# A change to a kernel

A Trainium2 kernel in raw Bass. Each change is traced through the code before it is run; then its result is given, and at the end why.

## The inputs

From the reference program:

~~~python
D_MODEL = 2048
BATCH = 1
SEQ = 128
DEPTH = 1
DEC_BATCH = 1
DEC_SEQ = 128
PAST_LEN = 128
GRID_W = 64
H_A = 8
DK_A = 128
DV_A = 128
CONV_K = 3
CHUNK = 64
H_B = 8
DQK_B = 64
DV_B = 2 * DQK_B
Q_BLOCK = 128
ROPE_BASE = 10000.0
N_GROUPS = 4
E_PER_GROUP = 8
N_EXPERTS = N_GROUPS * E_PER_GROUP
TOP_K = 2
D_FF_E = D_MODEL // 4
EPS = 1e-6
QKV_A = 2 * H_A * DK_A + H_A * DV_A
IN_SIZES = (QKV_A, H_A * DV_A, 2 * H_A, 2 * H_A, H_B * 2 * DQK_B, H_B * 2 * DQK_B, H_B * DV_B, 2 * D_MODEL)
N_IN = QKV_A + H_A * DV_A + 4 * H_A + 2 * H_B * 2 * DQK_B + H_B * DV_B + 2 * D_MODEL
F32 = jnp.float32
kernel_name = 'hybrid_deltanet_diffattn_hmoe_dit_step'
~~~

The reference program's inputs, by name, type and shape:

~~~text
x_prompt: float32 [1, 128, 2048]
x_sample: float32 [1, 128, 2048]
c: float32 [1, 2048]
state_delta: float32 [1, 1, 2, 8, 128, 128]
cache_k: float32 [1, 1, 8, 128, 128]
cache_v: float32 [1, 1, 8, 128, 128]
c_ctx: float32 [2048]
w_ada: float32 [1, 2048, 12288]
b_ada: float32 [1, 12288]
norm_mix: float32 [1, 2048]
norm_ffn: float32 [1, 2048]
w_in: float32 [1, 2048, 11296]
conv_a: float32 [1, 3, 3072]
a_log: float32 [1, 2, 8]
dt_bias: float32 [1, 2, 8]
onorm_a: float32 [1, 128]
lam: float32 [1, 4, 64]
subln_b: float32 [1, 128]
w_up_a: float32 [1, 1024, 2048]
w_up_b: float32 [1, 1024, 2048]
w_o: float32 [1, 2048, 2048]
w_rg: float32 [1, 2048, 4]
b_rg: float32 [1, 4]
w_re: float32 [1, 2048, 32]
b_re: float32 [1, 32]
w_e_gate: float32 [1, 32, 2048, 512]
w_e_up: float32 [1, 32, 2048, 512]
w_e_down: float32 [1, 32, 512, 2048]
norm_final: float32 [2048]
~~~

## The kernel

This version passes the check below. Parts that the changes do not touch are left out, as marked.

~~~python
from contextlib import ExitStack
import numpy as np
import concourse.bass as bass
from concourse import mybir
F32 = mybir.dt.float32
F32R = mybir.dt.float32r
I32 = mybir.dt.int32
ALU = mybir.AluOpType
ACT = mybir.ActivationFunctionType
AX = mybir.AxisListType.X
P = 128
NP = 2
D = 2048
KT = D // P
H = 8
HD = H * P
GW = 64
NG, EG = 4, 8
NE = NG * EG
FF = 512
EPS = 1e-6
LAM_INIT = 0.2
SLOTS = 8
SW = 2048
CAP = 64
PAIRS = NE // 2
MAX_SLABS = NP * P // CAP
LEVELS = 7
QKV_A = 3 * HD
R_IN = 4
R_BG = R_IN + 7
BG_ADA = [3, 3, 4, 4, 2, 2, 5, 5]
R_END = R_BG + 24
R_UPA, R_UPB, R_O, R_MOE = R_END, R_END + 2, R_END + 4, R_END + 8
HW = SW // 2
UNITS = 96
def unit_of(u):
    return u // 12, u % 12 < 4, u % 12 - (0 if u % 12 < 4 else 4)
C_ID, C_ONE, C_U, C_SU, C_IOTA, C_SEL, C_COS, C_SIN, C_TIE, C_THR, C_SEL2 = (
    0, 128, 256, 512, 640, 704, 960, 1024, 1088, 1096, 1099)
C_N = 1104
A_CONV, A_GATE, A_QB, A_OBT, A_OAT, A_TMP, A_N = 0, 6144, 8192, 14336, 16384, 18432, 24324
# ... lines 43 to 68 left out
        lo, hi = (i // s) % 2 == 0, (i // s) % 2 == 1
# ... lines 70 to 72 left out
def program(nc, x_prompt, x_sample, c, state_delta, cache_k, cache_v, c_ctx, w_ada, b_ada, norm_mix, norm_ffn,
# ... lines 74 to 77 left out
    with ctx:
        sb = lambda name, *shape, dt=F32: ctx.enter_context(nc.sbuf_tensor(name, [P, *shape], dt))
        sem = lambda name: ctx.enter_context(nc.semaphore(name))
        ring = sb("ring", SLOTS, SW)
        hT = sb("hT", KT, NP * P)
        with nc.sbuf_tensor("w_hi", [P, 2, 1024], F32R) as w_hi, nc.sbuf_tensor("w_lo", [P, 2, 1024], F32R) as w_lo:
            pass
        gate_rows = sb("gate_rows", 2, D)
        cst = sb("cst", C_N)
        with nc.sbuf_tensor("arena_start", [P, A_OBT], F32), \
                nc.sbuf_tensor("hT_hi", [P, KT, NP * P], F32R) as hT_hi, \
                nc.sbuf_tensor("hT_lo", [P, KT, NP * P], F32R) as hT_lo:
            pass
        arena = sb("arena", A_N)
        silu_cT = sb("silu_cT", KT, 32)
        cT = sb("cT", NP, KT)
# ... lines 94 to 97 left out
        w_ba = sb("w_ba", KT, 32)
        w_rt = sb("w_rt", KT, NG + NE)
        alog = sb("alog", 16)
        dtb = sb("dtb", 16)
        lamv = sb("lamv", 4, 64)
        onorm = sb("onorm", P)
        subln = sb("subln", P)
        b_rt = sb("b_rt", NG + NE)
        eps = sb("eps", 1)
        ba = sb("ba", NP, 32)
# ... lines 108 to 113 left out
        lam_t = sb("lam_t", 8)
# ... lines 115 to 118 left out
        ps = ctx.enter_context(nc.psum_tensor("ps", [P, 8, 512], F32))
        ident = cst[:, C_ID:C_ID + P]
        ones = cst[:, C_ONE:C_ONE + P]
        U = [cst[:, C_U + d * P:C_U + (d + 1) * P] for d in range(2)]
# ... lines 123 to 125 left out
        def ar(at, n):
            return arena[:, at:at + n]
        def heads(ap):
            return ap.rearrange("p (h d) -> p h d", d=P)
        def per_head(ap, n=P):
            return ap.unsqueeze(2).to_broadcast([P, ap.shape[1], n])
        def over_heads(ap, m=H):
            return ap.unsqueeze(1).to_broadcast([P, m, ap.shape[1]])
        def banks(a, n):
            return ps[:, a:a + n, :].rearrange("p b n -> p (b n)")
# ... lines 136 to 142 left out
        obT = ar(A_OBT, 2048).rearrange("p (h t) -> p h t", t=NP * P)
        oaT = ar(A_OAT, 2048).rearrange("p (h t) -> p h t", t=NP * P)
        slot_full = [sem(f"slot_full{j}") for j in range(SLOTS)]
        slot_used = [sem(f"slot_used{j}") for j in range(SLOTS)]
        round_done = slot_used[SLOTS - 1]
        boot_in = sem("boot_in")
        small_in = sem("small_in")
# ... lines 150 to 165 left out
        hi_w = sem("hi_w")
        lo_w = sem("lo_w")
        even_used = sem("even_used")
        ba_done = sem("ba_done")
        ba_saved = sem("ba_saved")
# ... lines 171 to 173 left out
        dve_step = sem("dve_step")
# ... lines 175 to 177 left out
        bag_dve = sem("bag_dve")
# ... lines 179 to 233 left out
        dl_oTs = sem("dl_oTs")
        bg_saved = sem("bg_saved")
        bg_turned = sem("bg_turned")
        bg_kept = sem("bg_kept")
        gm_ready = sem("gm_ready")
        up_done = sem("up_done")
        up_saved = sem("up_saved")
        mix_T = sem("mix_T")
        mix_Ts = sem("mix_Ts")
        gt_in = sem("gt_in")
        gt_done = sem("gt_done")
        gt_saved = sem("gt_saved")
        x_saved = sem("x_saved")
        x_in = sem("x_in")
        h2_T = sem("h2_T")
        h2_saved = sem("h2_saved")
        rt_done = sem("rt_done")
# ... lines 251 to 286 left out
        M_, V_, O_, K_ = (heads(ar(A_TMP + n * 1024, 1024)) for n in range(4))
        lvl = ar(A_TMP + 4096, LEVELS * 256).rearrange("p (n d i) -> p n d i", n=LEVELS, d=2)
        gm = ring[:, :, HW:SW].rearrange("p n (a m) -> p n a m", a=NP)
        mixed = ar(8192, 4096).rearrange("p (a n) -> p a n", a=NP)
        gt_b = ar(A_TMP, 4096).rearrange("p (a n) -> p a n", a=NP)
        gm_tmp = ar(12288, 2048)
        xres = ar(0, 4096).rearrange("p (a n) -> p a n", a=NP)
        xn2 = ar(4096, 4096).rearrange("p (a n) -> p a n", a=NP)
        h2 = xn2
        gt2_b = ar(8192, 4096).rearrange("p (a n) -> p a n", a=NP)
# ... lines 297 to 310 left out
        def router(*shape):
            n = int(np.prod(shape))
            rt_at[0] += n
            t = rt[:, rt_at[0] - n:rt_at[0]]
            return t.rearrange("p (a b) -> p a b", a=shape[0]) if len(shape) > 1 else t
# ... lines 316 to 326 left out
        x_dram = [x_prompt[0], x_sample[0]]
# ... lines 328 to 331 left out
        IN_COLS = [0, 1024, 2048, 3072, 4128, 5152, 6176]
        GM_COL = 7200
        def modulated(n, b):
            return (hT_odd if b % 2 else hT_even), 4 * n + b // 2 + 1
        block = ctx.enter_context(nc.Block())
        @block.sync
        def _(sp):
            def load(j, r, dst, src):
                if r > 0:
                    sp.wait_ge(slot_used[j], r)
                sp.dma_start(dst, src).then_inc(slot_full[j], 16)
            for s in range(2):
                for h in range(2):
# ... lines 345 to 363 left out
            for c in range(2):
                for h in range(2):
                    for j in range(SLOTS):
                        load(j, R_O + 2 * c + h, ring[:, j, 0:HW], wo_dram[:, 8 * h + j, c * HW:(c + 1) * HW])
            sp.wait_ge(up_saved, 8)
            def expert_round(part, i, r):
                for j in range(SLOTS):
# ... lines 371 to 388 left out
            def next_round(part, i):
                expert_round(part, i, sp.snap(seen))
                sp.reg_add(seen, seen, 1)
# ... lines 392 to 406 left out
        def _(pe):
            def full(j, r):
                pe.wait_ge(slot_full[j], 16 * (r + 1))
            def turn_norm(n):
                src = (xin, xn2)[n]
                for b in range(8):
                    if n == 1 and b % 4 == 0:
                        pe.wait_ge(gt_saved, 3 + b // 4)
                    for kk in range(2):
                        for p in range(NP):
                            last = pe.transpose(ps[:, b, (2 * kk + p) * P:(2 * kk + p + 1) * P],
                                                src[:, p, (2 * b + kk) * P:(2 * b + kk + 1) * P], ident)
                    last.then_inc(xn_turned, 1)
# ... lines 420 to 422 left out
            def turn_mod(s):
                pe.wait_ge(ada_saved, s + 1)
                for k in range(KT):
                    last = pe.matmul(ps[:, 4 * s, 2 * k:2 * k + 2], ada_rows[:, s, k * P:(k + 1) * P], sel2,
                                     start=True, stop=True)
                last.then_inc(mod_turned, 1)
            pe.wait_ge(silu_ready, 2)
            for s in range(2):
                if s == 1:
                    pe.wait_ge(vec_saved, 3)
                for q in range(4):
                    for j in range(4):
                        full((4 * q + j) % SLOTS, 2 * s + q // 2)
                    for n in range(4):
                        for j in range(4):
# ... lines 438 to 441 left out
                            if n == 3:
                                mm.then_inc(slot_used[k % SLOTS], 1)
                if s == 1:
                    turn_mod(0)
            turn_mod(1)
            pe.wait_ge(mod_saved, 2)
            pe.wait_ge(ada_saved, 2)
            pe.wait_ge(xn_ready, 1)
            turn_norm(0)
            def small_product(n, w, width, done):
                for k in range(KT):
                    if k % 2 == 0:
                        pe.wait_ge(*modulated(n, k // 2))
                    for p in range(NP):
                        mm = pe.matmul(ps[:, 0, width * p:width * (p + 1)], hT[:, k, p * P:(p + 1) * P], w[:, k, :],
                                       start=(k == 0 and p == 0), stop=(k == KT - 1), skip_group_check=True)
                mm.then_inc(done, 1)
            pe.wait_ge(small_in, 16 * 10)
            small_product(0, w_ba, 32, ba_done)
            def in_group(n, turned):
                b0 = 4 * (n % 2)
                for j in range(SLOTS):
                    for kk in range(2):
                        k = 2 * j + kk
                        if n == 0 and kk == 0:
                            pe.wait_ge(lo_x, j + 1)
                        pe.wait_ge(lo_w, KT * n + k + 1)
                        terms = ((w_hi, hT_hi), (w_hi, hT_lo), (w_lo, hT_hi))
                        for t, (w, x) in enumerate(terms):
                            if turned:
                                for m in range(8):
                                    mm = pe.matmul(ps[:, b0 + m // 2, 256 * (m % 2):256 * (m % 2) + 256],
                                                   w[:, kk, m * P:(m + 1) * P], x[:, k, :],
                                                   start=(k == 0 and t == 0 and m % 2 == 0),
                                                   stop=(k == KT - 1 and t == 2), skip_group_check=True)
                            else:
                                for p in range(NP):
                                    for h in range(2):
                                        mm = pe.matmul(ps[:, b0 + 2 * p + h, :], x[:, k, p * P:(p + 1) * P],
                                                       w[:, kk, h * 512:(h + 1) * 512], start=(k == 0 and t == 0),
                                                       stop=(k == KT - 1 and t == 2))
                        if kk == 0:
                            mm.then_inc(even_used, 1)
                        else:
                            mm.then_inc(slot_used[j], 1)
            for n in range(7):
                if n == 0:
                    pe.wait_ge(ba_saved, 1)
                if n >= 2:
                    pe.wait_ge(in_saved, n - 1)
                in_group(n, n < 3)
            unit = [0]
            def stream(n):
                for u in range(unit[0], min(unit[0] + n, UNITS)):
                    grp, is_ada, part = unit_of(u)
                    if part == 0:
                        if grp == 0:
                            pe.wait_ge(in_saved, 6)
                        else:
                            pe.wait_ge(bg_saved, 2 * grp - (1 if is_ada else 0))
                            if is_ada and grp <= 4:
                                pe.wait_ge(bg_kept, grp)
                    if is_ada:
                        for j in range(4):
                            full((4 * part + j) % SLOTS, R_BG + 3 * grp + part // 2)
                        for n2 in range(2):
                            for j in range(4):
                                k = 4 * part + j
                                mm = pe.matmul(ps[32 * j:32 * j + 32, 4 + n2, :], silu_cT[:, k, :],
                                               ring[:, k % SLOTS, n2 * 512:(n2 + 1) * 512], start=(part == 0),
                                               stop=(part == 3), tile_position=(0, 32 * j))
                                if n2 == 1:
                                    mm.then_inc(slot_used[k % SLOTS], 1)
                        continue
                    if part == 4 and grp < 4:
                        pe.wait_ge(bg_saved, 2 * grp + 1)
                        for k in range(8):
                            mm = pe.matmul(ps[:, 4, 2 * k:2 * k + 2], row_q[:, grp, k * P:(k + 1) * P], sel2,
                                           start=True, stop=True)
                        mm.then_inc(bg_turned, 1)
                    full(part, R_BG + 3 * grp + 2)
                    w = ring[:, part, 0:HW].rearrange("p (k n) -> p k n", k=2)
                    for kk in range(2):
                        for p in range(NP):
                            k = 2 * part + kk
                            mm = pe.matmul(ps[:, 6 + p, :], hT[:, k, p * P:(p + 1) * P], w[:, kk, :],
                                           start=(k == 0), stop=(k == KT - 1))
                    mm.then_inc(slot_used[part], 1)
                unit[0] += n
# ... lines 531 to 612 left out
            def each_head(bank, lhs, rhs):
                for h in range(H):
                    mm = pe.matmul(ps[:, bank + h // 4, (h % 4) * P:(h % 4 + 1) * P], lhs(h), rhs(h),
                                   start=True, stop=True)
                return mm
            for p in range(NP):
# ... lines 619 to 684 left out
                last.then_inc(dl_oT, 1)
            pe.wait_ge(dl_oTs, 2)
            pe.wait_ge(dl_Ss, 2)
            assert unit[0] >= 64
            pe.wait_ge(bg_saved, 11)
            for p in range(NP):
                if p == 1:
                    pe.wait_ge(gt_saved, 1)
                for b in range(4):
                    last = pe.matmul(ps[:, b, :], sel_row[p], gate_rows[:, 0, b * 512:(b + 1) * 512],
                                     start=True, stop=True)
                last.then_inc(gt_done, 1)
                stream(2)
            stream(UNITS - unit[0])
            for br, r in ((0, R_UPA), (1, R_UPB)):
                src = (oaT, obT)[br]
                for c in range(2):
                    for p in range(NP):
                        if br == 0 and c == 0:
                            pe.wait_ge(gt_saved, 2)
                        elif br == 0:
                            pe.wait_ge(bg_saved, 16)
                        else:
                            pe.wait_ge(up_saved, 2 * c + p + 1)
                        for k in range(H):
                            if p == 0:
                                full(k, r + c)
                            for n in range(2):
                                mm = pe.matmul(ps[:, 4 * c + 2 * p + n, :], src[:, k, p * P:(p + 1) * P],
                                               ring[:, k, n * 512:(n + 1) * 512], start=(k == 0), stop=(k == H - 1))
                            if p == 1:
                                mm.then_inc(slot_used[k], 1)
                        if p == 0:
                            mm.then_inc(up_done, 1)
            pe.wait_ge(up_saved, 8)
            for b in range(8):
                for kk in range(2):
                    for p in range(NP):
                        last = pe.transpose(ps[:, b, (2 * kk + p) * P:(2 * kk + p + 1) * P],
                                            mixed[:, p, (2 * b + kk) * P:(2 * b + kk + 1) * P], ident)
            last.then_inc(mix_T, 1)
            pe.wait_ge(mix_Ts, 1)
            for c in range(2):
                for k in range(KT):
                    full(k % SLOTS, R_O + 2 * c + k // SLOTS)
                    for p in range(NP):
                        for n in range(2):
                            mm = pe.matmul(ps[:, 4 * c + 2 * p + n, :], hT[:, k, p * P:(p + 1) * P],
                                           ring[:, k % SLOTS, n * 512:(n + 1) * 512], start=(k == 0), stop=(k == KT - 1))
                    mm.then_inc(slot_used[k % SLOTS], 1)
            for p in range(NP):
                pe.wait_ge(x_saved, 2 * p + 2)
                for b in range(4):
                    last = pe.matmul(ps[:, 4 * p + b, :], sel_row[p], gate_rows[:, 1, b * 512:(b + 1) * 512],
                                     start=True, stop=True)
                last.then_inc(gt_done, 1)
            pe.wait_ge(xn_ready, 2)
            turn_norm(1)
            small_product(1, w_rt, NG + NE, rt_done)
            for p in (1, 0):
                if p == 0:
                    pe.wait_ge(rt_log, 1)
# ... lines 747 to 764 left out
            def gather(half, t):
                if half == 0:
                    pe.wait_ge(mo_P, t)
                for k in range(8 * half, 8 * half + 8):
                    for p in range(NP):
                        mm = pe.matmul(ps[:, 3 + k // 4, (k % 4) * P:(k % 4 + 1) * P], h2[:, p, k * P:(k + 1) * P],
                                       onehot[:, p, :], start=(p == 0), stop=(p == 1))
                mm.then_inc(mo_gath, 1)
            def scatter(v):
                pe.wait_ge(mo_dns, v)
                pe.wait_ge(mo_PTs, v)
                for j in range(8):
                    if j >= 4:
                        pe.wait_ge(mo_ys, v * 8 + (j - 3))
                    pe.matmul(ps[:, 3 + j % 4, :], ohT[:, j // 4, :], oe[:, (j % 4) * 512:(j % 4 + 1) * 512],
                              start=True, stop=True).then_inc(mo_y, 1)
            def expand(part, v):
                for q in range(4):
                    for e in range(2):
                        pe.wait_ge(slot_full[2 * q + e], (v * 3 + (R_MOE - 3 + part + 1)) * 16)
                    for kk in range(4):
                        for e in range(2):
                            k = 4 * q + kk
                            mm = pe.matmul(ps[CAP * e:CAP * e + CAP, part, :], hg[:, k, CAP * e:CAP * e + CAP],
                                           ring[:, 2 * q + e, kk * 512:(kk + 1) * 512],
                                           start=(k == 0), stop=(k == KT - 1))
                            if kk == 3:
                                mm.then_inc(slot_used[2 * q + e], 1)
# ... lines 793 to 830 left out
        def _(dve):
            count = [0]
            def step(ins):
                ins.then_inc(dve_step, 1)
                count[0] += 1
                dve.wait_ge(dve_step, count[0])
            tt, ts, stt, red = dve.tensor_tensor, dve.tensor_scalar, dve.scalar_tensor_tensor, dve.tensor_reduce
            MUL, ADD, SUB, MAX, EQ = ALU.mult, ALU.add, ALU.subtract, ALU.max, ALU.is_equal
            roots = [0]
            def rsqrt_mean(ssq, out, n):
                w = ssq.shape[1]
                ts(ms[:, 0:w], ssq, 1.0 / n, EPS, MUL, ADD).then_inc(ms_ready, 1)
                roots[0] += 1
                dve.wait_ge(root_ready, roots[0])
                step(dve.reciprocal(out, rs[:, 0:w]))
# ... lines 846 to 855 left out
            for s in range(2):
                dve.wait_ge(mod_turned, s + 1)
                tt(mod[:, s, :, :], ps[:, 4 * s, 0:32].rearrange("p (k a) -> p k a", a=NP),
                   vecT[:, 16 * s:16 * s + 16].unsqueeze(2).to_broadcast([P, KT, NP]), ADD).then_inc(mod_saved, 1)
            dve.wait_ge(mod_saved, 2)
            def scaled_gain(n):
                gain = vecT[:, 96 + 16 * n:112 + 16 * n].unsqueeze(2).to_broadcast([P, KT, NP])
                stt(modA[:, n, :, :], mod[:, 3 * n + 1, :, :], 1.0, gain, ADD, MUL).then_inc(gain_ready, 1)
                dve.wait_ge(gain_ready, n + 1)
            scaled_gain(0)
            def modulate(n):
                for b in range(0, 8, 2):
                    out = hT[:, 2 * b:2 * b + 2, :].rearrange("p k (a t) -> p (k a) t", a=NP)
                    a = modA[:, n, 2 * b:2 * b + 2, :].rearrange("p k a -> p (k a)")
                    s = mod[:, 3 * n, 2 * b:2 * b + 2, :].rearrange("p k a -> p (k a)")
                    dve.wait_ge(xn_turned, 8 * n + b + 1)
                    step(tt(out, heads(ps[:, b, :]), per_head(a), MUL))
                    tt(out, out, per_head(s), ADD).then_inc(hT_even, 1)
            modulate(0)
            dve.wait_ge(ba_done, 1)
            dve.tensor_copy(ba[:, :, :], ps[:, 0, 0:64].rearrange("p (a n) -> p a n", a=NP)).then_inc(ba_saved, 1)
            dve.wait_ge(ba_saved, 1)
            dve.wait_ge(small_in, 16 * 10)
            al = ba[:, :, 16:32]
            sp_ = sc[:, 1, 0:32].rearrange("p (a n) -> p a n", a=NP)
            sg_ = sc[:, 0, 0:32].rearrange("p (a n) -> p a n", a=NP)
            step(tt(al, al, over_heads(dtb[:, :], NP), ADD))
            step(tt(lamv[:, 0, :], lamv[:, 0, :], lamv[:, 1, :], MUL))
            step(tt(lamv[:, 2, :], lamv[:, 2, :], lamv[:, 3, :], MUL))
            step(red(lam_t[:, 0:1], lamv[:, 0, :], AX, ADD))
            step(red(lam_t[:, 1:2], lamv[:, 2, :], AX, ADD))
            step(ts(subln[:, :], subln[:, :], 1.0 - LAM_INIT, None, MUL))
            stt(sp_, al, -1.0, al, MUL, MAX).then_inc(bag_dve, 1)
            def conv(n, b):
                dve.wait_ge(conv_mid, 4 * n + b + 1)
                for m in (2 * b, 2 * b + 1):
                    conv_taps(n, m)
            def conv_taps(n, m):
                src = ps[:, 4 * (n % 2) + m // 2, 256 * (m % 2):256 * (m % 2) + 256].rearrange("p (a t) -> p a t", a=NP)
                dst = convT[:, 8 * n + m, :].rearrange("p (a t) -> p a t", a=NP)
                step(stt(dst[:, :, 1:P], src[:, :, 0:P - 1], cw[:, 0, 8 * n + m:8 * n + m + 1], dst[:, :, 1:P], MUL, ADD))
                last = stt(dst[:, :, 0:P - 1], src[:, :, 1:P], cw[:, 2, 8 * n + m:8 * n + m + 1], dst[:, :, 0:P - 1], MUL, ADD)
                if m == 7:
                    last.then_inc(in_saved, 1)
            def bag():
                dve.wait_ge(bag_exp, 1)
                step(ts(sc[:, :, 0:32], sc[:, :, 0:32], 1.0, None, ADD))
                step(tt(lam_t[:, 2:3], lam_t[:, 0:1], lam_t[:, 1:2], SUB))
                step(ts(lam_t[:, 2:3], lam_t[:, 2:3], LAM_INIT, None, ADD))
                dve.reciprocal(beta[:, :, :], sg_).then_inc(bag_dve, 1)
                dve.wait_ge(bag_exp, 2)
                step(stt(al, al, 0.0, sp_, MAX, ADD))
                step(stt(g[:, :, :], al, -1.0, over_heads(alog[:, :], NP), MUL, MUL))
                dve.tensor_copy(sc[:, 0, 32:33], g[:, 0, 0:1]).then_inc(bag_ready, 1)
            for n in range(7):
                for k in range(KT):
                    j, kk = k // 2, k % 2
                    if n == 0 and kk == 0:
                        dve.wait_ge(hi_x, j + 1)
                        tt(hT_lo[:, k:k + 2, :], hT[:, k:k + 2, :], hT_hi[:, k:k + 2, :].bitcast(F32), SUB).then_inc(lo_x, 1)
                    dve.wait_ge(hi_w, KT * n + k + 1)
                    tt(w_lo[:, kk, :], ring[:, j, kk * 1024:(kk + 1) * 1024], w_hi[:, kk, :].bitcast(F32),
                       SUB).then_inc(lo_w, 1)
                    if 1 <= n <= 3 and k % 4 == 3:
                        conv(n - 1, k // 4)
                if n == 4:
                    bag()
            for p in range(NP):
                nk = 1 + p
# ... lines 925 to 941 left out
                K = nk * P
# ... lines 943 to 978 left out
            def diagonals(q):
                tt(heads(l2_buf[:, 1024 * q:1024 * (q + 1)]), over_heads(ident), per_head(sc[:, 1, 8 * q:8 * q + 8]),
                   MUL).then_inc(l2_diag, 1)
# ... lines 982 to 991 left out
            for p in range(NP):
                for d in range(2):
# ... lines 994 to 1035 left out
                    def block_mask(lv):
                        tt(M_, At, over_heads(lvl[:, lv, d, :]), MUL).then_inc(dl_M, 1)
                    block_mask(0)
                    for lv in range(LEVELS):
# ... lines 1040 to 1047 left out
                        if lv < LEVELS - 1:
                            block_mask(lv + 1)
                            dve.wait_ge(dl_Y, (LEVELS - 2) * n + lv)
                            dve.wait_ge(dl_T, (LEVELS - 1) * n + lv)
                            tt(T_, T_, heads(banks(0, 2)), SUB).then_inc(dl_T, 1)
                        dve.wait_ge(dl_Yt, (LEVELS - 1) * n + lv)
                        dve.wait_ge(dl_Tt, LEVELS * n + lv)
                        tt(Tt, Tt, heads(banks(2, 2)), SUB).then_inc(dl_Tt, 1)
                    if p == 0:
                        dve.wait_ge(dl_Vs, n + 1)
# ... lines 1058 to 1070 left out
                if p == 0:
                    dve.wait_ge(dl_oT, 1)
            def add_gate(dst, p, first, bank):
                dve.wait_ge(gt_done, first + p + 1)
                dve.wait_ge(gt_in, 16 * (first + 2))
                tt(dst[:, p, :], dst[:, p, :], banks(bank, 4), ADD).then_inc(gt_saved, 1)
            for p in range(NP):
                add_gate(gt_b, p, 0, 0)
            dve.wait_ge(bg_kept, 4)
            for s in (3, 4):
                step(tt(mod[:, s, :, :], mod[:, s, :, :],
                        vecT[:, 16 * s:16 * s + 16].unsqueeze(2).to_broadcast([P, KT, NP]), ADD))
            scaled_gain(1)
            dve.wait_ge(gm_ready, 1)
            for br in range(2):
                for c in range(2):
                    for p in range(NP):
                        if p == 0:
                            dve.wait_ge(up_done, 2 * br + c + 1)
                        else:
                            dve.wait_ge(round_done, R_UPA + 2 * br + c + 1)
                        up = banks(4 * c + 2 * p, 2).rearrange("p (s n) -> p s n", s=2)
                        mix = mixed[:, p, c * HW:(c + 1) * HW].rearrange("p (s n) -> p s n", s=2)
                        gates = gm[:, 4 * br + 2 * c:4 * br + 2 * c + 2, p, :]
                        if br == 0:
                            tt(mix, up, gates, MUL).then_inc(up_saved, 1)
                        else:
                            t = gm_tmp[:, 0:HW].rearrange("p (s n) -> p s n", s=2)
                            dve.wait_ge(up_saved, 4 + 2 * c + p)
                            step(tt(t, up, gates, MUL))
                            tt(mix, mix, t, ADD).then_inc(up_saved, 1)
            dve.wait_ge(gt_saved, 2)
            dve.wait_ge(x_in, 32)
            for c in range(2):
                dve.wait_ge(round_done, R_O + 2 * c + 2)
                for p in range(NP):
                    cols = slice(c * HW, (c + 1) * HW)
                    step(tt(gt_b[:, p, cols], banks(4 * c + 2 * p, 2), gt_b[:, p, cols], MUL))
                    tt(xres[:, p, cols], xres[:, p, cols], gt_b[:, p, cols], ADD).then_inc(x_saved, 1)
            add_gate(gt2_b, 0, 2, 0)
            dve.wait_ge(ssq_ready, 4)
            rsqrt_mean(mx[:, 0:2], den[:, 0:2], D)
# ... lines 1113 to 1120 left out
            dve.memset(oe, 0.0).then_inc(mo_dns, 1)
            dve.wait_ge(rt_done, 1)
            tt(r_log, ps[:, 0, 0:72].rearrange("p (a n) -> p a n", a=NP), over_heads(b_rt[:, :], NP),
               ADD).then_inc(rt_log, 1)
# ... lines 1125 to 1127 left out
            def first_max(out, vals, top, t, n):
                step(red(top, vals, AX, MAX))
                step(tt(t, vals, per_head(top, n), EQ))
                step(tt(t, t, over_heads(cst[:, C_TIE:C_TIE + n], NP), MUL))
                step(red(r_tm, t, AX, MAX))
                step(tt(out, t, per_head(r_tm, n), EQ))
# ... lines 1134 to 1176 left out
            def one_hots(at, t):
                pos4 = r_pos[:, :, bass.ds(at, 2)].unsqueeze(3).to_broadcast([P, NP, 2, CAP])
                comb4 = r_comb[:, :, bass.ds(at, 2)].unsqueeze(3).to_broadcast([P, NP, 2, CAP])
                tt(oh4, iota4, pos4, EQ).then_inc(mo_oh, 1)
                dve.wait_ge(mo_oh, t)
                tt(ohc4, oh4, comb4, MUL).then_inc(mo_P, 1)
            def gathered_back(v):
                dve.wait_ge(mo_ys, v * 8)
                for j in range(8):
                    dve.wait_ge(mo_y, v * 8 + (j - 7))
                    tt(yacc_b[:, j, :], yacc_b[:, j, :], ps[:, 3 + j % 4, :], ADD).then_inc(mo_ys, 1)
# ... lines 1188 to 1219 left out
        def _(act):
            A = act.activation
            roots = [0]
            def root(w):
                roots[0] += 1
                act.wait_ge(ms_ready, roots[0])
                A(rs[:, 0:w], ms[:, 0:w], ACT.Sqrt).then_inc(root_ready, 1)
            def bcast(row):
                return row.partition_broadcast(P)
# ... lines 1229 to 1255 left out
            def modulate(n):
                act.wait_ge(gain_ready, n + 1)
                for b in range(1, 8, 2):
                    act.wait_ge(xn_turned, 8 * n + b + 1)
                    for i in range(4):
                        k, p = 2 * b + i // 2, i % 2
                        last = A(hT[:, k, p * P:(p + 1) * P], ps[:, b, i * P:(i + 1) * P], ACT.Identity,
                                 scale=modA[:, n, k, p:p + 1], bias=mod[:, 3 * n, k, p:p + 1])
                    last.then_inc(hT_odd, 1)
# ... lines 1265 to 1282 left out
            def conv_silu(g, half):
                act.wait_ge(in_saved, g + 1)
                y = convT[:, 8 * g + 4 * half:8 * g + 4 * half + 4, :].rearrange("p m t -> p (m t)")
                A(y, y, ACT.Silu).then_inc(conv_done, 1)
# ... lines 1287 to 1316 left out
            def keep(n):
                for u in range(unit[0], min(unit[0] + n, UNITS)):
                    grp, is_ada, part = unit_of(u)
                    if is_ada and part == 3:
                        act.wait_ge(round_done, R_BG + 3 * grp + 2)
                        A(row_q[:, grp % 4, :], banks(4, 2), ACT.Copy).then_inc(bg_saved, 1)
                    elif not is_ada and part == 4 and grp < 4:
                        act.wait_ge(bg_turned, grp + 1)
                        half = grp % 2
                        A(mod[:, 3 + grp // 2, 8 * half:8 * half + 8, :].rearrange("p k a -> p (k a)"),
                          ps[:, 4, 0:16], ACT.Copy).then_inc(bg_kept, 1)
                    elif not is_ada and part == 7:
                        act.wait_ge(round_done, R_BG + 3 * grp + 3)
                        A(ring[:, grp, HW:SW], banks(6, 2), ACT.Copy).then_inc(bg_saved, 1)
                unit[0] += n
# ... lines 1332 to 1374 left out
            for p in range(NP):
# ... lines 1376 to 1379 left out
                for d in range(2):
                    n = 2 * p + d
                    if p == 1:
                        act.wait_ge(*((dl_S, 2) if d == 0 else (dl_S0, 2)))
                        act.dma_start(K_, state_delta[0, 0, d].rearrange("h k v -> k h v")).then_inc(s0_in, 16)
                    if n:
# ... lines 1386 to 1389 left out
                    for lv in range(LEVELS):
                        if lv:
                            act.wait_ge(dl_X, LEVELS * n + lv + 1)
                            A(flat(X_), banks(0, 2), ACT.Copy).then_inc(dl_Xs, 1)
                        keep(1)
                    act.wait_ge(dl_V, n + 1)
                    A(flat(M_), banks(2, 2), ACT.Copy).then_inc(dl_Vs, 1)
                    keep(1)
                    if p == 0:
                        keep(1)
                        act.wait_ge(dl_S, n + 1)
                        A(flat(T_), banks(2, 2), ACT.Copy).then_inc(dl_Ss, 1)
                        act.wait_ge(dl_Ss, n + 1)
                        act.dma_start(new_state[0, 0, d].rearrange("h k v -> k h v"), T_).then_inc(st_out, 16)
                root(8)
                keep(2)
                act.wait_ge(dl_oT, p + 1)
                A(oaT[:, :, p * P:(p + 1) * P], heads(banks(2, 2)), ACT.Copy).then_inc(dl_oTs, 1)
            def load_gate_bias(section, dst):
                for p in range(NP):
                    act.dma_start(dst[:, p, :], bcast(b_ada[0, section * D:(section + 1) * D])).then_inc(gt_in, 16)
            act.wait_ge(dl_on, 2)
            load_gate_bias(2, gt_b)
            for p in range(NP):
                act.dma_start(xres[:, p, :], x_dram[p]).then_inc(x_in, 16)
            keep(UNITS - unit[0])
            act.wait_ge(bg_saved, 16)
            A(ring[:, :, HW:SW], ring[:, :, HW:SW], ACT.Sigmoid).then_inc(gm_ready, 1)
            act.wait_ge(mix_T, 1)
            load_gate_bias(5, gt2_b)
            A(hT[:, :, :].rearrange("p k t -> p (k t)"), banks(0, 8), ACT.Copy).then_inc(mix_Ts, 1)
            for p in range(NP):
                act.wait_ge(x_saved, p + 3)
                A(junk[:, p, :], xres[:, p, :], ACT.Square, accum_out=mx[:, p:p + 1]).then_inc(ssq_ready, 1)
            root(2)
            modulate(1)
            for p in (1, 0):
                act.wait_ge(h2_T, 2 - p)
                A(h2[:, p, :], banks(4 * p, 4), ACT.Copy).then_inc(h2_saved, 1)
                if p == 1:
                    act.wait_ge(rt_dve, 1)
# ... lines 1431 to 1438 left out
            def save_gathered(half, t):
                act.wait_ge(mo_gath, t * 2 + (half - 1))
                A(hg[:, 8 * half:8 * half + 8, :].rearrange("p k s -> p (k s)"), banks(3 + 2 * half, 2),
                  ACT.Copy).then_inc(mo_gaths, 1)
            with act.Fori(0, n_slabs):
                t = act.snap(turn)
# ... lines 1445 to 1447 left out
                with act.Fori(0, PAIRS):
                    v, t = act.snap(seen), act.snap(turn)
                    act.wait_ge(round_done, v * 3 + (R_MOE - 2))
                    A(a_silu, ps[:, 0, :], ACT.Silu).then_inc(mo_silu, 1)
                    act.wait_ge(mo_PT, v)
# ... lines 1453 to 1466 left out
_INS = ['x_prompt', 'x_sample', 'c', 'state_delta', 'cache_k', 'cache_v', 'c_ctx', 'w_ada', 'b_ada', 'norm_mix',
        'norm_ffn', 'w_in', 'conv_a', 'a_log', 'dt_bias', 'onorm_a', 'lam', 'subln_b', 'w_up_a', 'w_up_b', 'w_o',
        'w_rg', 'b_rg', 'w_re', 'b_re', 'w_e_gate', 'w_e_up', 'w_e_down', 'norm_final']
_OUTS = [(1, P, D), (1, P, D), (1, 1, 2, H, P, P), (1, 1, H, P, P), (1, 1, H, P, P)]
def kernel(**inputs):
# ... lines 1472 to 1477 left out
    for name, a in given.items():
        arrays[f"in_{name}_dram"] = a
        args.append(nc.dram_tensor(f"in_{name}_dram", a.shape, mybir.dt.from_np(a.dtype), kind="ExternalInput").ap())
    for i, shape in enumerate(_OUTS):
        args.append(nc.dram_tensor(f"out_{i}_dram", shape, F32, kind="ExternalOutput").ap())
# ... lines 1483 to 1486 left out
~~~

## The check

Each version is built for the chip and then run in the instruction-level simulator with its race detector on. The run must end, and the outputs must be finite and agree with the reference within bounds. A version can fail by a data race, a semaphore race, a deadlock, NaN or inf, wrong values, a read of memory that it has not written, or a refusal by the build. The simulator fills memory that was never written with NaN and refuses most reads of bytes that still belong to an earlier tile. The race detector takes semaphore waits and drains, with what follows from them, as order. Queue order serves between TensorE's matmuls and transposes, except in the row-tile case below; on another engine it does not order a compute instruction's write after an earlier compute instruction's read, whatever the distance. It also counts as data races, when nothing orders them, two engines on one PSUM bank and 32-partition quadrant, reads included; two matmuls from different row tiles of one tiling mode into one bank and quadrant; and two Pool instructions in which different Q7 cores both read or both write the same 16 partitions, the cores being counted from each operand's start partition. A wait on an engine's compute instruction covers its earlier compute instructions. Most reads of SBUF or PSUM bytes last written under another tensor's name are refused, padding included.

## Change 1, to the kernel above

~~~diff
--- before.py
+++ after.py
@@ -79,6 +79,10 @@
         sb = lambda name, *shape, dt=F32: ctx.enter_context(nc.sbuf_tensor(name, [P, *shape], dt))
         sem = lambda name: ctx.enter_context(nc.semaphore(name))
         ring = sb("ring", SLOTS, SW)
+        with nc.sbuf_tensor("ob_hi", [P, H, NP * P], F32R) as ob_hi, nc.sbuf_tensor("ob_lo", [P, H, NP * P], F32R) as ob_lo:
+            pass
+        with nc.sbuf_tensor("mix_lo", [P, KT, NP * P], F32R) as mix_lo:
+            pass
         hT = sb("hT", KT, NP * P)
         with nc.sbuf_tensor("w_hi", [P, 2, 1024], F32R) as w_hi, nc.sbuf_tensor("w_lo", [P, 2, 1024], F32R) as w_lo:
             pass
@@ -87,6 +91,12 @@
         with nc.sbuf_tensor("arena_start", [P, A_OBT], F32), \
                 nc.sbuf_tensor("hT_hi", [P, KT, NP * P], F32R) as hT_hi, \
                 nc.sbuf_tensor("hT_lo", [P, KT, NP * P], F32R) as hT_lo:
+            pass
+        with nc.sbuf_tensor("oa_hi", [P, H, NP * P], F32R) as oa_hi, \
+                nc.sbuf_tensor("oa_lo", [P, H, NP * P], F32R) as oa_lo, \
+                nc.sbuf_tensor("wo_hi", [P, 2, HW], F32R) as wo_hi, nc.sbuf_tensor("wo_lo", [P, 2, HW], F32R) as wo_lo, \
+                nc.sbuf_tensor("arena_mixed", [P, 4096], F32), \
+                nc.sbuf_tensor("mix_hi", [P, KT, NP * P], F32R) as mix_hi:
             pass
         arena = sb("arena", A_N)
         silu_cT = sb("silu_cT", KT, 32)
@@ -236,10 +246,12 @@
         bg_turned = sem("bg_turned")
         bg_kept = sem("bg_kept")
         gm_ready = sem("gm_ready")
-        up_done = sem("up_done")
         up_saved = sem("up_saved")
         mix_T = sem("mix_T")
-        mix_Ts = sem("mix_Ts")
+        src_hi = sem("src_hi")
+        src_lo = sem("src_lo")
+        mixed_hi = sem("mixed_hi")
+        mixed_lo = sem("mixed_lo")
         gt_in = sem("gt_in")
         gt_done = sem("gt_done")
         gt_saved = sem("gt_saved")
@@ -333,6 +345,8 @@
         GM_COL = 7200
         def modulated(n, b):
             return (hT_odd if b % 2 else hT_even), 4 * n + b // 2 + 1
+        def split_piece(i):
+            return i % SLOTS, R_UPA + i // SLOTS, 7 * KT + i + 1
         block = ctx.enter_context(nc.Block())
         @block.sync
         def _(sp):
@@ -448,16 +462,17 @@
             pe.wait_ge(ada_saved, 2)
             pe.wait_ge(xn_ready, 1)
             turn_norm(0)
-            def small_product(n, w, width, done):
+            def small_product(n, bank, w, width, done):
+                pe.wait_ge(*modulated(n, bank))
                 for k in range(KT):
                     if k % 2 == 0:
                         pe.wait_ge(*modulated(n, k // 2))
                     for p in range(NP):
-                        mm = pe.matmul(ps[:, 0, width * p:width * (p + 1)], hT[:, k, p * P:(p + 1) * P], w[:, k, :],
+                        mm = pe.matmul(ps[:, bank, width * p:width * (p + 1)], hT[:, k, p * P:(p + 1) * P], w[:, k, :],
                                        start=(k == 0 and p == 0), stop=(k == KT - 1), skip_group_check=True)
                 mm.then_inc(done, 1)
             pe.wait_ge(small_in, 16 * 10)
-            small_product(0, w_ba, 32, ba_done)
+            small_product(0, 4, w_ba, 32, ba_done)
             def in_group(n, turned):
                 b0 = 4 * (n % 2)
                 for j in range(SLOTS):
@@ -485,7 +500,7 @@
                         else:
                             mm.then_inc(slot_used[j], 1)
             for n in range(7):
-                if n == 0:
+                if n == 1:
                     pe.wait_ge(ba_saved, 1)
                 if n >= 2:
                     pe.wait_ge(in_saved, n - 1)
@@ -696,42 +711,42 @@
                 last.then_inc(gt_done, 1)
                 stream(2)
             stream(UNITS - unit[0])
-            for br, r in ((0, R_UPA), (1, R_UPB)):
-                src = (oaT, obT)[br]
+            def split_product(i, k, last_k, c, hi, lo):
+                slot, _, count = split_piece(i)
+                pe.wait_ge(lo_w, count)
+                for t, (x, w) in enumerate(((hi, wo_hi), (lo, wo_hi), (hi, wo_lo))):
+                    for p in range(NP):
+                        for n in range(2):
+                            mm = pe.matmul(ps[:, 4 * c + 2 * p + n, :], x[:, k, p * P:(p + 1) * P],
+                                           w[:, i % 2, n * 512:(n + 1) * 512], start=(k == 0 and t == 0),
+                                           stop=(k == last_k and t == 2))
+                mm.then_inc(slot_used[slot], 1)
+            for br in range(2):
+                hi, lo = ((oa_hi, oa_lo), (ob_hi, ob_lo))[br]
+                pe.wait_ge(src_lo, br + 1)
                 for c in range(2):
-                    for p in range(NP):
-                        if br == 0 and c == 0:
-                            pe.wait_ge(gt_saved, 2)
-                        elif br == 0:
-                            pe.wait_ge(bg_saved, 16)
-                        else:
-                            pe.wait_ge(up_saved, 2 * c + p + 1)
-                        for k in range(H):
-                            if p == 0:
-                                full(k, r + c)
-                            for n in range(2):
-                                mm = pe.matmul(ps[:, 4 * c + 2 * p + n, :], src[:, k, p * P:(p + 1) * P],
-                                               ring[:, k, n * 512:(n + 1) * 512], start=(k == 0), stop=(k == H - 1))
-                            if p == 1:
-                                mm.then_inc(slot_used[k], 1)
-                        if p == 0:
-                            mm.then_inc(up_done, 1)
-            pe.wait_ge(up_saved, 8)
+                    if br == 1:
+                        pe.wait_ge(up_saved, 2 * c + 2)
+                    elif c == 0:
+                        pe.wait_ge(gt_saved, 2)
+                    else:
+                        pe.wait_ge(bg_saved, 16)
+                    for k in range(H):
+                        split_product(16 * br + 8 * c + k, k, H - 1, c, hi, lo)
             for b in range(8):
+                if b % 4 == 0:
+                    pe.wait_ge(up_saved, 6 + b // 2)
                 for kk in range(2):
                     for p in range(NP):
                         last = pe.transpose(ps[:, b, (2 * kk + p) * P:(2 * kk + p + 1) * P],
                                             mixed[:, p, (2 * b + kk) * P:(2 * b + kk + 1) * P], ident)
-            last.then_inc(mix_T, 1)
-            pe.wait_ge(mix_Ts, 1)
+                last.then_inc(mix_T, 1)
             for c in range(2):
+                pe.wait_ge(mixed_lo, 4 * c + 4)
                 for k in range(KT):
-                    full(k % SLOTS, R_O + 2 * c + k // SLOTS)
-                    for p in range(NP):
-                        for n in range(2):
-                            mm = pe.matmul(ps[:, 4 * c + 2 * p + n, :], hT[:, k, p * P:(p + 1) * P],
-                                           ring[:, k % SLOTS, n * 512:(n + 1) * 512], start=(k == 0), stop=(k == KT - 1))
-                    mm.then_inc(slot_used[k % SLOTS], 1)
+                    if c == 0 and k >= 8 and k % 2 == 0:
+                        pe.wait_ge(mixed_lo, k // 2 + 1)
+                    split_product(32 + 16 * c + k, k, KT - 1, c, mix_hi, mix_lo)
             for p in range(NP):
                 pe.wait_ge(x_saved, 2 * p + 2)
                 for b in range(4):
@@ -740,7 +755,7 @@
                 last.then_inc(gt_done, 1)
             pe.wait_ge(xn_ready, 2)
             turn_norm(1)
-            small_product(1, w_rt, NG + NE, rt_done)
+            small_product(1, 0, w_rt, NG + NE, rt_done)
             for p in (1, 0):
                 if p == 0:
                     pe.wait_ge(rt_log, 1)
@@ -872,20 +887,21 @@
                     step(tt(out, heads(ps[:, b, :]), per_head(a), MUL))
                     tt(out, out, per_head(s), ADD).then_inc(hT_even, 1)
             modulate(0)
-            dve.wait_ge(ba_done, 1)
-            dve.tensor_copy(ba[:, :, :], ps[:, 0, 0:64].rearrange("p (a n) -> p a n", a=NP)).then_inc(ba_saved, 1)
-            dve.wait_ge(ba_saved, 1)
-            dve.wait_ge(small_in, 16 * 10)
             al = ba[:, :, 16:32]
             sp_ = sc[:, 1, 0:32].rearrange("p (a n) -> p a n", a=NP)
             sg_ = sc[:, 0, 0:32].rearrange("p (a n) -> p a n", a=NP)
-            step(tt(al, al, over_heads(dtb[:, :], NP), ADD))
-            step(tt(lamv[:, 0, :], lamv[:, 0, :], lamv[:, 1, :], MUL))
-            step(tt(lamv[:, 2, :], lamv[:, 2, :], lamv[:, 3, :], MUL))
-            step(red(lam_t[:, 0:1], lamv[:, 0, :], AX, ADD))
-            step(red(lam_t[:, 1:2], lamv[:, 2, :], AX, ADD))
-            step(ts(subln[:, :], subln[:, :], 1.0 - LAM_INIT, None, MUL))
-            stt(sp_, al, -1.0, al, MUL, MAX).then_inc(bag_dve, 1)
+            def bag_inputs():
+                dve.wait_ge(ba_done, 1)
+                dve.tensor_copy(ba[:, :, :], ps[:, 4, 0:64].rearrange("p (a n) -> p a n", a=NP)).then_inc(ba_saved, 1)
+                dve.wait_ge(ba_saved, 1)
+                dve.wait_ge(small_in, 16 * 10)
+                step(tt(al, al, over_heads(dtb[:, :], NP), ADD))
+                step(tt(lamv[:, 0, :], lamv[:, 0, :], lamv[:, 1, :], MUL))
+                step(tt(lamv[:, 2, :], lamv[:, 2, :], lamv[:, 3, :], MUL))
+                step(red(lam_t[:, 0:1], lamv[:, 0, :], AX, ADD))
+                step(red(lam_t[:, 1:2], lamv[:, 2, :], AX, ADD))
+                step(ts(subln[:, :], subln[:, :], 1.0 - LAM_INIT, None, MUL))
+                stt(sp_, al, -1.0, al, MUL, MAX).then_inc(bag_dve, 1)
             def conv(n, b):
                 dve.wait_ge(conv_mid, 4 * n + b + 1)
                 for m in (2 * b, 2 * b + 1):
@@ -918,6 +934,8 @@
                        SUB).then_inc(lo_w, 1)
                     if 1 <= n <= 3 and k % 4 == 3:
                         conv(n - 1, k // 4)
+                    if n == 0 and k == 3:
+                        bag_inputs()
                 if n == 4:
                     bag()
             for p in range(NP):
@@ -1081,32 +1099,51 @@
                 step(tt(mod[:, s, :, :], mod[:, s, :, :],
                         vecT[:, 16 * s:16 * s + 16].unsqueeze(2).to_broadcast([P, KT, NP]), ADD))
             scaled_gain(1)
-            dve.wait_ge(gm_ready, 1)
-            for br in range(2):
-                for c in range(2):
-                    for p in range(NP):
-                        if p == 0:
-                            dve.wait_ge(up_done, 2 * br + c + 1)
-                        else:
-                            dve.wait_ge(round_done, R_UPA + 2 * br + c + 1)
-                        up = banks(4 * c + 2 * p, 2).rearrange("p (s n) -> p s n", s=2)
-                        mix = mixed[:, p, c * HW:(c + 1) * HW].rearrange("p (s n) -> p s n", s=2)
-                        gates = gm[:, 4 * br + 2 * c:4 * br + 2 * c + 2, p, :]
-                        if br == 0:
-                            tt(mix, up, gates, MUL).then_inc(up_saved, 1)
-                        else:
-                            t = gm_tmp[:, 0:HW].rearrange("p (s n) -> p s n", s=2)
-                            dve.wait_ge(up_saved, 4 + 2 * c + p)
-                            step(tt(t, up, gates, MUL))
-                            tt(mix, mix, t, ADD).then_inc(up_saved, 1)
-            dve.wait_ge(gt_saved, 2)
-            dve.wait_ge(x_in, 32)
-            for c in range(2):
+            def low_part(lo, x, hi):
+                return tt(lo, x, hi.bitcast(F32), SUB)
+            def merge(r, p):
+                br, c = r // 2, r % 2
+                dve.wait_ge(round_done, R_UPA + r + 1)
+                dve.wait_ge(gm_ready, 4 * br + 2 * c + 2)
+                up = banks(4 * c + 2 * p, 2).rearrange("p (s n) -> p s n", s=2)
+                mix = mixed[:, p, c * HW:(c + 1) * HW].rearrange("p (s n) -> p s n", s=2)
+                gates = gm[:, 4 * br + 2 * c:4 * br + 2 * c + 2, p, :]
+                if br == 0:
+                    tt(mix, up, gates, MUL).then_inc(up_saved, 1)
+                else:
+                    t = gm_tmp[:, 0:HW].rearrange("p (s n) -> p s n", s=2)
+                    dve.wait_ge(up_saved, 4 + 2 * c + p)
+                    step(tt(t, up, gates, MUL))
+                    tt(mix, mix, t, ADD).then_inc(up_saved, 1)
+            def residual(c, p):
+                dve.wait_ge(gt_saved, 2)
+                dve.wait_ge(x_in, 32)
                 dve.wait_ge(round_done, R_O + 2 * c + 2)
-                for p in range(NP):
-                    cols = slice(c * HW, (c + 1) * HW)
-                    step(tt(gt_b[:, p, cols], banks(4 * c + 2 * p, 2), gt_b[:, p, cols], MUL))
-                    tt(xres[:, p, cols], xres[:, p, cols], gt_b[:, p, cols], ADD).then_inc(x_saved, 1)
+                cols = slice(c * HW, (c + 1) * HW)
+                step(tt(gt_b[:, p, cols], banks(4 * c + 2 * p, 2), gt_b[:, p, cols], MUL))
+                tt(xres[:, p, cols], xres[:, p, cols], gt_b[:, p, cols], ADD).then_inc(x_saved, 1)
+            dve.wait_ge(src_hi, 1)
+            low_part(oa_lo[:, :, :], oaT, oa_hi[:, :, :]).then_inc(src_lo, 1)
+            for i in range(64):
+                slot, _, at = split_piece(i)
+                dve.wait_ge(hi_w, at)
+                low_part(wo_lo[:, i % 2, :], ring[:, slot, 0:HW], wo_hi[:, i % 2, :]).then_inc(lo_w, 1)
+                if i == 8:
+                    dve.wait_ge(src_hi, 2)
+                    low_part(ob_lo[:, :, :], obT, ob_hi[:, :, :]).then_inc(src_lo, 1)
+                if i in (10, 12, 18, 20, 26, 28):
+                    merge(i // 8 - 1, (i % 8 - 2) // 2)
+                if i == 33:
+                    merge(3, 0)
+                    merge(3, 1)
+                    for b in range(8):
+                        dve.wait_ge(mixed_hi, b + 1)
+                        low_part(mix_lo[:, 2 * b:2 * b + 2, :].rearrange("p k t -> p (k t)"), ps[:, b, :],
+                                 mix_hi[:, 2 * b:2 * b + 2, :].rearrange("p k t -> p (k t)")).then_inc(mixed_lo, 1)
+                if i in (50, 53):
+                    residual(0, (i - 50) // 3)
+            for p in range(NP):
+                residual(1, p)
             add_gate(gt2_b, 0, 2, 0)
             dve.wait_ge(ssq_ready, 4)
             rsqrt_mean(mx[:, 0:2], den[:, 0:2], D)
@@ -1410,14 +1447,32 @@
                     act.dma_start(dst[:, p, :], bcast(b_ada[0, section * D:(section + 1) * D])).then_inc(gt_in, 16)
             act.wait_ge(dl_on, 2)
             load_gate_bias(2, gt_b)
-            for p in range(NP):
-                act.dma_start(xres[:, p, :], x_dram[p]).then_inc(x_in, 16)
+            act.wait_ge(dl_oTs, 2)
+            A(oa_hi[:, :, :], oaT, ACT.Copy).then_inc(src_hi, 1)
             keep(UNITS - unit[0])
-            act.wait_ge(bg_saved, 16)
-            A(ring[:, :, HW:SW], ring[:, :, HW:SW], ACT.Sigmoid).then_inc(gm_ready, 1)
-            act.wait_ge(mix_T, 1)
-            load_gate_bias(5, gt2_b)
-            A(hT[:, :, :].rearrange("p k t -> p (k t)"), banks(0, 8), ACT.Copy).then_inc(mix_Ts, 1)
+            for i in range(64):
+                slot, r, _ = split_piece(i)
+                act.wait_ge(slot_full[slot], 16 * (r + 1))
+                if i >= 2:
+                    before, r_before, _ = split_piece(i - 2)
+                    act.wait_ge(slot_used[before], r_before + 1)
+                A(wo_hi[:, i % 2, :], ring[:, slot, 0:HW], ACT.Copy).then_inc(hi_w, 1)
+                if i < 8:
+                    act.wait_ge(bg_saved, 2 * i + 2)
+                    A(ring[:, i, HW:SW], ring[:, i, HW:SW], ACT.Sigmoid).then_inc(gm_ready, 1)
+                if i == 4:
+                    act.wait_ge(bg_saved, 16)
+                    A(ob_hi[:, :, :], obT, ACT.Copy).then_inc(src_hi, 1)
+                if i == 18:
+                    act.wait_ge(round_done, R_UPA + 2)
+                    for p in range(NP):
+                        act.dma_start(xres[:, p, :], x_dram[p]).then_inc(x_in, 16)
+                if i == 33:
+                    for b in range(8):
+                        act.wait_ge(mix_T, b + 1)
+                        A(mix_hi[:, 2 * b:2 * b + 2, :].rearrange("p k t -> p (k t)"), ps[:, b, :],
+                          ACT.Copy).then_inc(mixed_hi, 1)
+                    load_gate_bias(5, gt2_b)
             for p in range(NP):
                 act.wait_ge(x_saved, p + 3)
                 A(junk[:, p, :], xres[:, p, :], ACT.Square, accum_out=mx[:, p:p + 1]).then_inc(ssq_ready, 1)
~~~

### Trace

1. The diff in its order.
 - New aliases: `ob_hi`/`ob_lo` and `mix_lo` lie over `hT`. `oa_hi`, `oa_lo`, `wo_hi`, `wo_lo`, `arena_mixed`, `mix_hi` lie over `arena`.
 - Semaphores: `up_done` and `mix_Ts` go; `src_hi`, `src_lo`, `mixed_hi`, `mixed_lo` come.
 - `split_piece(i)` gives slot, round and the `hi_w`/`lo_w` count.
 - `small_product` takes a bank: 4 for n=0, 0 for n=1. The `ba_saved` wait moves from group 0 to group 1.
 - PE: the up and `w_o` products become `split_product` over 64 pieces. Transposes signal `mix_T` per bank and wait `up_saved` 6, then 8.
 - DVE: `bag_inputs` moves to n=0, k=3. The merge and residual become a 64-piece loop.
 - ACT: a 64-piece loop makes the high parts, the sigmoids, the x loads, `mix_hi` and the gate bias load.

2. Alias layout. `ob_hi` and `ob_lo` are 8·256 floats each, 4096 together, exactly `hT`. `mix_lo` is 16·256 = 4096 floats, the same bytes. Over the arena, in floats: `oa_hi` 0..2048, `oa_lo` 2048..4096, `wo_hi` 4096..6144, `wo_lo` 6144..8192, `arena_mixed` 8192..12288, `mix_hi` 12288..16384. All fit below A_N = 24324, so no space is added.

3. Small product. Does bank 4 get overwritten before `modulate(0)` has read it? `pe.wait_ge(*modulated(0, 4))` waits `hT_even` ≥ 3, which follows the DVE read of bank 4. Group 0 uses banks 0..3, and group 1 waits `ba_saved` before banks 4..7. Those orders hold. `bag_inputs` now runs behind `hi_w` 4, so ACT must not wait `bag_dve` 1 before its fourth high part; that ACT code is left out and cannot be judged.

4. Counts. The in groups leave `hi_w` and `lo_w` at 7·16 = 112. Piece 0 waits 113, piece 63 waits 176. Rounds: i=0 gives R_UPA, i=16 gives R_UPA+2 = R_UPB, i=32 gives R_O, i=63 gives slot 7, R_O+3. These match the old loads. Double buffering: ACT at i waits for piece i-2 on `slot_used`, and DVE follows through `hi_w`. PE frees a slot only after `lo_w`, so the ring reads by ACT and DVE are covered.

5. Merges. i=10, 12, 18, 20, 26, 28 give r,p = (0,0),(0,1),(1,0),(1,1),(2,0),(2,1); i=33 gives both of r=3. PE piece 16 waits `up_saved` 2 (DVE i=12) and piece 24 waits 4 (DVE i=20); neither DVE step needs a later PE piece. `gm_ready` waits are 2, 4, 6, 8, matching the sigmoids of slots up to 7. No cycle appears.

6. `ob_hi` is written at ACT i=4 after `bag`-independent `bg_saved` 16, by which the last reads of `hT` by `stream` are done. `mix_lo` is written by DVE after `round_done` R_UPA+4, when pieces 24..31 have ended and with them all reads of `ob_hi`/`ob_lo`. `xres` over `oa_hi`/`oa_lo` is loaded after `round_done` R_UPA+2, when branch 0 has ended. All three close on those waits.

7. `mix_hi` against its bytes' former users. Block b of `mix_hi` holds 2·256 = 512 floats, so b=0 is arena 12288..12800 and b=1 is 12800..13312. `gm_tmp = ar(12288, 2048)`, and `t = gm_tmp[:, 0:HW]` is 12288..13312. Is the last use of `t` ordered before ACT's first `mix_hi` write?
 - DVE uses `t` in `merge(3, 0)` and `merge(3, 1)`, both at i=33: `step(tt(t, up, gates, MUL))`, then `tt(mix, mix, t, ADD)`. These raise `up_saved` to 7 and 8.
 - ACT at i=33 waits `slot_used` of piece 31, copies `wo_hi`, then `act.wait_ge(mix_T, b + 1)` with b=0 and writes `mix_hi[:, 0:2, :]`.
 - `mix_T` 1 comes from the bank 0 transposes. Those stand behind `pe.wait_ge(up_saved, 6 + b // 2)` with b=0, that is 6. The value 6 is reached by `merge(2, 1)` at DVE i=28.
 - Only b=4 waits for 8, so `mix_T` 1..4 say nothing of `merge(3, *)`.

8. Does any other wait supply the order? ACT's waits up to that point are `slot_full`, `slot_used` (pieces ≤ 31), `bg_saved`, `round_done` R_UPA+2 and `mix_T`. Piece 31 depends on `lo_w` of piece 31, which is before i=33 on DVE. In the other direction, `merge(3, 0)` waits `round_done` R_UPA+4, `gm_ready` 8 and `hi_w` of piece 33. ACT raises that `hi_w` before its `mix_hi` writes, so it does not cover them. Nothing orders the two engines on 12288..13312.

9. Likely timing. After `hi_w` of piece 33, ACT may go directly to `mix_hi` b=0, because the four transposes of bank 0 need only piece 31 to have finished. DVE still has the 1024-column low part of piece 33 and then writes `t`. So the writes meet in practice: DVE would store `t` over `mix_hi` blocks 0 and 1. Later `low_part(mix_lo..., mix_hi...)` would read bytes last written under `arena`, or wrong values. Both consequences come after the unordered write pair.

10. Remaining places. PE c=0 pieces rewrite banks 0..3 after `mixed_lo` 4, which follows both the ACT and DVE reads of them; c=1 waits 8. k=8 waits 5 and k=14 waits 8, matching block k//2. ACT reads bank b and DVE reads it only after `mixed_hi` b+1, so no bank is shared. `gt2_b` loads over `mixed` after `mix_T` 8. `residual(0, *)` at i=50, 53 waits `round_done` R_O+2 (pieces 32..47), which DVE has already served. `obT` at 14336..16384 is overwritten by `mix_hi` only from b=4, after `up_saved` 8.

11. Weighing. The counts, rounds and bank hand-overs hold. The relaxed first transpose wait lets ACT write `mix_hi` blocks 0 and 1 while DVE still uses `gm_tmp` in the r=3 merges, with no semaphore between. This absence of order holds on every schedule, and it precedes the possible foreign-name read or wrong values. The forecast is a data race in SBUF.

Verdict before the run: it fails with a data race (chance of passing: 4 in 100).

### Result

The version failed with a data race.

~~~text
RaceCondition: Single-core race (core 0)
WRITE(arena) without proper synchronization with prior op WRITE(mix_hi) which is Activation instruction #351, but this WRITE is only synchronized with Activation instructions through #350.
Prior Instruction I-8646 : ACT Activation wait:S[mix_T]>=1 out=[dt.float32r@mix_hi_set:[[4096, 128], [1, 512]]] in=[dt.float32@ps_set:[[4096, 128], [1, 512]], 0, 1, 0] func=ActivationFunctionType.Copy  update:S[mixed_hi]++1
Current Instruction I-7482 : DVE TensorTensor wait:S[up_saved]>=6 out=[dt.float32@arena_set+12288:[[24324, 128], [1, 1024]]] in=[dt.float32@ps_set+2048:[[4096, 128], [1, 1024]], dt.float32@ring_set+13312:[[16384, 128], [2048, 2], [1, 512]]] op=AluOpType.mult  update:S[dve_step]++1
~~~

## Trying a fix

Step 7 found it. The write of `t` that waits `up_saved` ≥ 6 is `merge(3, 0)`: bank 4, `ring` offset 13312 in slot 6, `arena` from 12288. The prior write, behind `mix_T` ≥ 1, is `mix_hi` block 0. `mix_T` 1 must follow `up_saved` 8.

~~~diff
--- before.py
+++ after.py
@@ -735,6 +735,6 @@
                         split_product(16 * br + 8 * c + k, k, H - 1, c, hi, lo)
             for b in range(8):
-                if b % 4 == 0:
-                    pe.wait_ge(up_saved, 6 + b // 2)
+                if b == 0:
+                    pe.wait_ge(up_saved, 8)
                 for kk in range(2):
                     for p in range(NP):
~~~

Every `mix_T` now follows both r=3 merges, so ACT writes `mix_hi` only after the last read of `t`. The new risk is a cycle: the merges need `hi_w` of piece 33, and ACT gives that after `slot_used` of piece 31, which PE raises before this wait. So none closes. No space or count changes. Likely remaining danger is a fault in later code that the race hid, partly in left-out lines. Chance of passing: 86 in 100.

The patched version passed the check.

The pass confirms that the race on `t` is gone and that the later wait closes no cycle. The patched version was not run on a chip. The patch adds more order than needed: only blocks 0 and 1 share bytes with `t`. It gives up the overlap of bank 0 to 3 transposes with the r = 3 merges. "`mix_T` 1 must follow `up_saved` 8" is stricter than the rule: a wait of ACT itself for `up_saved` 8 before block 0 would order the same writes, and with `gm_tmp` outside those bytes `t` would need no such wait. The wait of ACT itself was not run.

## Why change 1 failed

The checker's rule decides the case: two engines may write the same bytes only when a semaphore wait or a drain, or what follows from them, orders the writes. Before the change, `pe.wait_ge(up_saved, 8)` stood before all the transposes, and their copy went to `hT`, away from `gm_tmp`.

A chip could compute wrong values: the Trainium skill's architecture overview calls unsynced concurrent access to the same memory a real hazard. Either the merge product or the high part of the mixed rows can be overwritten.

The trace in hindsight. Steps 7 and 8 decided it: they named the two writes, the shared bytes and the wait that lets them meet, and both hold.

Block 4 of `mix_hi` starts at 14336, past `t`, so the wait of 8 at b = 4 came too late to protect blocks 0 and 1.

Step 3 leaves ACT's `bag_dve` wait to left-out lines; the patched version contains the same move of `bag_inputs` and passes, so it does not hang there in the simulator. The ring, bank and `hT` hand-overs of steps 4, 5, 6 and 10 are also in the patched version. The later corruption named in step 9 was not reached in the failing run, which stopped at the race.

To carry over. When a wait is relaxed so that a first part can start early, and a new alias is laid over an arena, list each scratch buffer in the alias's bytes and check that some wait orders its last use before the first write of each part that shares its bytes, not only before the last part.
